# A change to a kernel

A Trainium2 kernel in raw Bass. Each change is traced through the code before it is run; then its result is given, and at the end why.

## The inputs

From the reference program:

~~~python
D_MODEL = 1024
BATCH = 1
SEQ = 512
DEPTH = 2
HEAD_DIM = 64
N_HEADS_MOBA = 8
N_HEADS_DIL = 8
N_HEADS_EVEN = N_HEADS_MOBA + N_HEADS_DIL
EVEN_WIDTH = N_HEADS_EVEN * HEAD_DIM
MOBA_BLOCK = 256
MOBA_TOPK = 3
MOBA_Q_CHUNK = 32
DIL_PAIRS = ((128, 1), (512, 4), (2048, 16))
N_HEADS_DIFF = 8
DIFF_HEAD_DIM = 64
DIFF_WIDTH = N_HEADS_DIFF * 2 * DIFF_HEAD_DIM
DIFF_Q_BLOCK = 128
DIFF_EPS = 1e-5
D_FF = 2816
CONV_WIDTH = 3
ROPE_THETA = 10000.0
NORM_EPS = 1e-6
N_EVEN = (DEPTH + 1) // 2
N_ODD = DEPTH // 2
f32 = jnp.float32
RET_HEADS = 4
RET_QK_DIM = 128
RET_V_DIM = 256
MLSTM_HEADS = 4
MLSTM_QK_DIM = 128
MLSTM_V_DIM = 256
CONV_WIDTH_2 = 4
CHUNK = 128
D_FF_2 = -(-8 * D_MODEL // (3 * 256)) * 256
ROPE_BASE = 10000.0
NORM_EPS_2 = 1e-5
DEEPNORM_ALPHA = (2 * DEPTH) ** 0.25
DEEPNORM_BETA = (8 * DEPTH) ** -0.25
RET_QK = RET_HEADS * RET_QK_DIM
RET_V = RET_HEADS * RET_V_DIM
ML_QK = MLSTM_HEADS * MLSTM_QK_DIM
ML_V = MLSTM_HEADS * MLSTM_V_DIM
def setup_inputs(seed=0):
    out = dict(first_inputs(seed))
    for name, value in second_inputs(seed + 1).items():
        if name != "x":
            out[name + "_2"] = value
    return out
def setup_inputs(seed=0):
    import zlib
    import numpy as np
    out = dict(_drawn_inputs(seed))
    spreads = {}
    factors = {'odd_lambda_q1': 3.726,
     'odd_lambda_k2': 8.0,
     'b_merge_2': 8.0,
     'conv_b_2': 8.0,
     'ret_norm_g_2': 36.179,
     'mlstm_norm_g_2': 34.876}
    for name, (base, spread) in spreads.items():
        noise = np.random.default_rng([zlib.crc32(name.encode()), seed]).standard_normal(out[name].shape)
        drawn = base * np.exp(spread * noise) if base else spread * noise
        out[name] = __import__('jax').numpy.asarray(drawn.astype(out[name].dtype))
    for name, factor in factors.items():
        out[name] = (out[name] * factor).astype(out[name].dtype)
    return out
~~~

## The kernel

This version passes the check below. Parts that the changes do not touch are left out, as marked.

~~~python
import math
from contextlib import ExitStack
import numpy as np
import concourse.bass as bass
from concourse import mybir
from concourse.alu_op_type import AluOpType as ALU
F32 = mybir.dt.float32
F32R = mybir.dt.float32r
BF16 = mybir.dt.bfloat16
ACT = mybir.ActivationFunctionType
AX_X = mybir.AxisListType.X
P = 128
S = 512
D = 1024
DT = D // P
TB = S // P
D_FF = 2816
FT = D_FF // P
# ... lines 19 to 22 left out
DEPTH = 2
ALPHA = (2 * DEPTH) ** 0.25
# ... lines 25 to 50 left out
    def fm(name, layer, k, c0, c1):
        for c in range(c0, c1, 256):
            for k0 in range(0, k // P, 4):
                out.append((name, layer, k0, min(4, k // P - k0), c, 256))
# ... lines 55 to 91 left out
RAW, HL = 3, 4
SUMSQ, SUM, SPREAD, SPARE = 4, 5, 6, 7
ON_POOL = 6
# ... lines 95 to 102 left out
        if flow not in self.sems:
# ... lines 104 to 107 left out
    def mark(self, flow, *keys, by=1):
        self.count[flow] = self.count.get(flow, 0) + by
        for key in keys:
            self.at[flow, key] = self.count[flow]
        return self.sem(flow), by
    def after(self, flow, key):
        value = self.at.get((flow, key), 0)
        assert value or not self.final, (flow, key)
        return self.sem(flow), value
class Counting:
    def matmul(self, *a, **k):
        return self
# ... lines 120 to 124 left out
        self.engine, self.passed = engine, {}
    def wait_ge(self, sem, value):
        if value > self.passed.get(sem.name, 0):
            self.passed[sem.name] = value
            self.engine.wait_ge(sem, value)
class Memory:
    def __init__(self, nc, banks):
        self.banks = banks
        self.bank = [banks[:, b * S:(b + 1) * S] for b in range(8)]
# ... lines 134 to 138 left out
        self.h_hi = at("h_hi", [P, DT, S], F32R, h)
        self.h_lo = at("h_lo", [P, DT, S], F32R, h + 16 * K)
# ... lines 141 to 143 left out
        self.scr = [at(f"scratch{i}", [P, S], F32, big + 88 * K + 2 * K * i) for i in range(4)]
# ... lines 145 to 152 left out
        self.ones = small("ones", P)
        self.eps = small("eps", 2)
        self.masks = small("masks_bf16", 6 * P, BF16)
        self.stats = small("stats", 256)
        self.scr += [small(f"scratch{4 + i}", S) for i in range(2)]
        self.r_bc = small("inverse_rms", S)
        self.tally = small("diagonals", S)
# ... lines 160 to 162 left out
        for st in "ed":
# ... lines 164 to 172 left out
        self.hid_hi = [at(f"hid_hi_{i}", [P, FT, S], F32R, big) for i in range(4)]
        self.hid_lo = [at(f"hid_lo_{i}", [P, FT, S], F32R, big + 44 * K) for i in range(4)]
# ... lines 175 to 191 left out
        self.mix_hi = two("mix_hi", [P, DT, S], F32R, 0)
        self.mix_lo = two("mix_lo", [P, DT, S], F32R, 16 * K)
    def p(self, name, i=0, n=1):
        return self.par[:, PARAMS[name][0] + i:PARAMS[name][0] + i + n]
    def mask_row(self, g, width):
        return self.scr[4 + g // (DT // 2)][:, S - width:S]
    def bank_pair(self, b, width):
        return self.banks[:, b * S:(b + 2) * S].rearrange("p (c s) -> p c s", c=2)[:, :, 0:width]
    def col_pair(self, m, what, i):
        return self.stats[:, 16 * (m % 8):16 * (m % 8) + 32].rearrange("p (c k) -> p c k", c=2)[:, :, 4 * what + i]
    def col(self, m, what, i=0, n=1):
        return self.stats[:, 16 * (m % 8) + 4 * what + i:16 * (m % 8) + 4 * what + i + n]
f32 = lambda ap: ap.bitcast(F32)
every_column = lambda column: column.to_broadcast([P, P])
table = lambda tables, name: tables[:, TABLES[name][0]:sum(TABLES[name])]
HEAD_BATCHES = {5: (0, 3), 8: (3, 6), 10: (6, 8)}
# ... lines 208 to 220 stand in the diff
    def tm(self, beside):
        for panel in range(2):
            for n in range(DT // 2):
                self.next_unit()
                if n == DT // 2 - 1:
                    yield panel
                next(beside, None)
        for _ in beside:
            pass
# ... lines 230 to 254 left out
def pe_program(e, fl, m):
    w = Once(e)
    mark, after, bank = fl.mark, fl.after, m.bank
    freed = [None] * 8
    at = {"unit": 0, "turn": 0}
    def bank_is_free(b):
        if freed[b]:
            w.wait_ge(*after(*freed[b]))
    def unit_is_split():
        u = at["unit"]
        at["unit"] += 1
# ... lines 266 to 272 stand in the diff
            f0 = tile0 + 2 * panel
            kt = 0
            while kt < k_tiles:
                u = unit_is_split()
# ... lines 277 to 282 stand in the diff
                    for step, (wt, a) in enumerate(((wh, hi), (wh, lo), (wl, hi))):
                        for j, b in enumerate(banks):
                            if kt == 0 and step == 0:
                                bank_is_free(b)
                            mm = e.matmul(bank[b][:, :], wt[:, k, j * P:(j + 1) * P], a[:, kt, :],
                                          start=kt == 0 and step == 0, stop=kt == k_tiles - 1 and step == 2)
                    kt += 1
                mm.then_inc(*mark("gemm", ("unit", u), *[("tile", st, f0 + j) for j in range(2) if kt == k_tiles]))
# ... lines 291 to 296 stand in the diff
                after_panel()
    def gemm_tm(st, hi, lo, ready, evacuated, beside):
        for panel in range(2):
            for kt0 in range(0, DT, 2):
                u = unit_is_split()
                wh = m.w_hi[u % HL][:, :].rearrange("p (k c) -> p k c", k=2)
                wl = m.w_lo[u % HL][:, :].rearrange("p (k c) -> p k c", k=2)
                for k in range(2):
                    kt = kt0 + k
                    w.wait_ge(*after(ready[0], (ready[2], kt)))
                    w.wait_ge(*after(ready[1], (ready[2], kt)))
                    for pair in ((0, 1), (2, 3)):
                        for step, (a, wt) in enumerate(((hi, wh), (lo, wh), (hi, wl))):
                            for t in pair:
                                if kt == 0 and step == 0:
                                    bank_is_free(t)
                                mm = e.matmul(bank[t][:, :], a[:, kt, t * P:(t + 1) * P], wt[:, k, :],
# ... lines 314 to 318 left out
                if kt != DT - 1:
                    mm.then_inc(*mark("gemm", ("unit", u)))
                next(beside, None)
        for _ in beside:
            pass
    def keep_clock(n):
        w.wait_ge(*after("masks", 0))
        bank_is_free(SPARE)
        for _ in range(n):
            e.matmul(bank[SPARE][:, :], m.ident_bf, m.causal_t_bf, start=True, stop=True)
    def sum_square(tile, first, last, *keys):
        w.wait_ge(*after("small_in", 2))
        bank_is_free(SUMSQ)
        for tb in range(TB):
# ... lines 333 to 338 stand in the diff
        for f in (6, 7):
            w.wait_ge(*after("squared", (st, f)))
            sum_square(m.scr[4 + f % 2], False, f == 7, (st, f))
        freed[SUMSQ] = ("root", st)
    def spread_columns(b, first):
        for tb in range(TB):
            mm = e.matmul(bank[b][:, tb * P:(tb + 1) * P], every_column(m.stats[:, first + tb:first + tb + 1]), m.ident[:, :],
                          start=tb == 0, stop=True, skip_group_check=True)
        return mm
    def spread_inverse(st):
        w.wait_ge(*after("r_col", st))
        bank_is_free(SPREAD)
        spread_columns(SPREAD, 208).then_inc(*mark("spread", st))
    def spread_for_products(st):
        spread_inverse(st)
        freed[SPREAD] = ("r_bc", st)
    def attention(st):
# ... lines 356 to 400 left out
        def head_squares(n):
# ... lines 402 to 405 left out
            for tb in range(TB):
                mm = e.matmul(bank[b][:, tb:tb + 1], m.scr[4 + n % 2][:, tb * P:(tb + 1) * P], m.ones[:, 0:1],
# ... lines 408 to 427 left out
        ready = ("h_hi", "h_lo", st)
        if st == "e":
            gemm_fm("eq", DT, DT, m.h_hi, m.h_lo, ready, lambda f: ("rope_t", ("eq", f)),
                    after_panel=lambda: (flush_squares(st), spread_for_products(st)))
        else:
            gemm_fm("dq", DT, DT, m.h_hi, m.h_lo, ready, lambda f: ("rope_t", ("dq", f)),
                    beside=lambda: flush_squares(st), after_panel=lambda: spread_for_products(st))
# ... lines 435 to 437 left out
        for what, g, i in attention_steps(st):
# ... lines 439 to 448 left out
            elif what == "finish_next":
                for _ in finishing:
                    pass
                finishing = finish_heads(g, i)
        return lambda: [None for _ in finishing]
    def ffn(tag, st, conv):
        ready = ("h_hi", "h_lo", st)
        for panel in range(FT // 2):
            first = conv and panel == 0
            gemm_fm("g" + tag, 2, DT, m.h_hi, m.h_lo, ready, lambda f: ("gate_in" if conv else "gate_act", (tag, f)), 2 * panel,
# ... lines 459 to 495 stand in the diff
        ready = ("h_hi", "h_lo", st)
        def products(kind, h, score_banks, prepare_banks):
            if kind == "m":
                b = prepare_banks[h % 2]
                w.wait_ge(*after("row_max", L))
                w.wait_ge(*after("tables_in", "select" + L))
                bank_is_free(b)
# ... lines 503 to 557 left out
        for kt in range(DT):
# ... lines 559 to 561 left out
        freed[GB] = ("row_z", L)
# ... lines 563 to 566 left out
        for tb in range(TB):
            e.transpose(bank[6][:, tb * 4:tb * 4 + 4], m.row[2][layer][R, tb * P:(tb + 1) * P], m.ident[R, R])
        w.wait_ge(*after("row_floor", L))
        for tb in range(TB):
            t1 = e.transpose(bank[6][:, 16 + tb * 4:20 + tb * 4], m.row[0][layer][R, tb * P:(tb + 1) * P], m.ident[R, R])
        t1.then_inc(*mark("row_columns", L))
        freed[6] = ("floor", L)
        gemm_tm("mv" + L, m.h_hi, m.h_lo, ready, lambda panel, t: ("v_act" if t % 2 else "v_dve", ("m" + L, panel, t)), begin("m"))
        finish("m")
        def gated(kind, name):
# ... lines 577 to 587 left out
            for panel in range(DT // 2):
                gemm_fm(name + L, 2, DT, m.h_hi, m.h_lo, ready, lambda f: ("out_gate", (kind + L, f)), 2 * panel)
# ... lines 590 to 592 left out
        gated("r", "rg")
        for panel in range(DT // 2):
            gemm_fm("ga" + L, 2, DT, m.h_hi, m.h_lo, ready, lambda f: ("merge_gate", ("r" + L, f)), 2 * panel)
            gemm_fm("pr" + L, 2, DT, m.z_hi[layer], m.z_lo[layer], ("z_hi", "z_lo", "r" + L), lambda f: ("merged_r", (L, f)), 2 * panel)
        gated("m", "mo")
# ... lines 598 to 604 stand in the diff
    assert at["unit"] == N_UNITS
def act_program(e, fl, m, x_in):
    w = Once(e)
    mark, after, bank, scr, stats = fl.mark, fl.after, m.bank, m.scr, m.stats
    at = {"unit": 0, "split": 0}
    def split_unit():
        u = at["split"]
        if u < N_UNITS:
            n = UNITS[u][3] * UNITS[u][5]
            w.wait_ge(*after(f"raw_landed{u % RAW}", u))
            if u >= HL:
                w.wait_ge(*after("gemm", ("unit", u - HL)))
            e.activation(m.w_hi[u % HL][:, 0:n], m.raw[u % RAW][:, 0:n], ACT.Copy).then_inc(*mark("w_hi", u))
# ... lines 618 to 622 left out
    walk = Panels(next_unit)
    def square(st, f):
        if f == 0:
            e.activation(m.tally[:, :], m.x[:, 0, :], ACT.Square).then_inc(*mark("squared", (st, 0)))
            return
        if f >= 3:
            w.wait_ge(*after("tally", (st, f - 2)))
        e.activation(scr[4 + f % 2][:, :], m.x[:, f, :], ACT.Square).then_inc(*mark("squared", (st, f)))
    def root(st, eps, summed):
        w.wait_ge(*after("sumsq", summed))
        e.activation(stats[:, 208:212], bank[SUMSQ][:, 0:TB], ACT.Sqrt, bias=m.eps[:, eps:eps + 1],
                     scale=1.0 / D).then_inc(*mark("root", st))
# ... lines 635 to 642 stand in the diff
                    e.activation(m.h_hi[:, f, :], m.x[:, f, :], ACT.Copy, scale=m.p(gain, f)).then_inc(*mark("h_hi", (st, f)))
            for f, _ in tiles:
                w.wait_ge(*after("x_new", (gemm, f)))
                square(st, f)
    def attention(st):
# ... lines 648 to 719 left out
        for _ in walk.fm(DT, DT):
# ... lines 721 to 725 left out
        for panel in walk.tm(early_scores()):
            for t in (1, 3):
                w.wait_ge(*after("gemm", ("tm", st + "v", panel, t)))
                e.activation(v[:, t, panel * 512:(panel + 1) * 512], bank[t][:, :], ACT.Copy,
                             scale=stats[:, 208 + t:209 + t]).then_inc(*mark("v_act", (st, panel, t)))
# ... lines 731 to 749 left out
        for f, _ in tiles:
            w.wait_ge(*after(made, (tag, f)))
            e.activation(m.hid_hi[int(tag)][:, f, :], scr[2 + f % 2][:, :], ACT.Copy).then_inc(*mark("hid_hi", (tag, f)))
    def conv_ffn(tag, st):
        def last_tap(f, channels, t):
            e.activation(scr[t][:, :], scr[4 + f % 2][:, :], ACT.Identity, bias=m.p("fconv_b" + tag, channels),
                         scale=m.p("fconv_w" + tag, 2 * 2 * FT + channels)).then_inc(*mark("last_tap", (tag, channels)))
# ... lines 757 to 765 left out
        for panel in range(FT // 2):
            first = panel == 0
# ... lines 768 to 771 left out
            for tiles in walk.fm(2, DT, 2 * panel):
                for f, _ in tiles:
                    w.wait_ge(*after("value_in", (tag, f)))
                    if f >= 2:
                        w.wait_ge(*after("hid_lo", (tag, f - 2)))
                    last_tap(f, FT + f, 2 + f % 2)
                hidden(tag, tiles, "hid")
    def ffn(tag):
        for panel in range(FT // 2):
            for tiles in walk.fm(2, DT, 2 * panel):
                for f, b in tiles:
                    w.wait_ge(*after("gemm", ("tile", "g" + tag, f)))
                    if f >= 2:
                        w.wait_ge(*after("value_in", (tag, f - 2)))
# ... lines 786 to 805 stand in the diff
            for j in range(2):
                c0 = (2 * panel + j) * width
                copy = e.activation(dst[:, t, c0:c0 + DV], bank[t][:, j * DV:(j + 1) * DV], ACT.Copy)
            copy.then_inc(*mark("v_act", (key, panel, t)))
    def outputs(kind, h):
        for tb in range(TB):
            c = h * TB + tb
            w.wait_ge(*after("outputs", (kind + L, h, tb)))
            e.activation(m.tm[kind][layer][:, tb, h * DV:(h + 1) * DV], bank[4 + tb][:, 0:DV],
                         ACT.Copy).then_inc(*mark("out_row", (kind + L, h, tb)))
            if kind == "m":
                e.activation(stats[:, 48 + c:49 + c], bank[4 + tb][:, DV:DV + 1],
                             ACT.Copy).then_inc(*mark("out_den", (kind + L, h, tb)))
    def gates(h, b):
# ... lines 820 to 823 left out
        for sb in range(TB):
            bias = stats[:, 64 + sb * NH2 + h:65 + sb * NH2 + h]
# ... lines 826 to 843 left out
        for panel in range(DT // 2):
            for tiles in walk.fm(2, DT, 2 * panel):
                for f, b in tiles:
                    w.wait_ge(*after("gemm", ("tile", ("rg" if kind == "r" else "mo") + L, f)))
# ... lines 848 to 855 left out
    def merge_gates(kind, panel):
        for tiles in walk.fm(2, DT, 2 * panel):
            for f, b in tiles:
                w.wait_ge(*after("gemm", ("tile", ("ga" if kind == "r" else "gb") + L, f)))
# ... lines 860 to 863 left out
                e.activation(scr[f % 2][:, :], bank[b][:, :], ACT.Sigmoid,
                             bias=m.p("b_merge" + L, (kind == "m") * DT + f)).then_inc(*mark("merge_gate", (kind + L, f)))
# ... lines 866 to 877 left out
    for n, st in enumerate("ed"):
        rest = attention(st)
# ... lines 880 to 886 left out
    for layer in range(DEPTH):
        L = str(layer)
        for tiles in walk.fm(DT, DT):
            for f, b in tiles:
                w.wait_ge(*after("gemm", ("tile", "qk" + L, f)))
# ... lines 892 to 895 left out
        for panel in walk.tm(iter(())):
# ... lines 897 to 900 left out
        e.activation(stats[:, 32:48], stats[:, 0:32].rearrange("p (c two) -> p c two", two=2)[:, :, 1], ACT.Sqrt,
                     bias=m.eps[:, 1:2]).then_inc(*mark("head_root", "r" + L))
        R = slice(0, NH2)
        z, _, a_row, _ = [t[layer] for t in m.row]
# ... lines 905 to 912 left out
        e.activation(tmp, tmp, ACT.Ln, bias=m.ones[R, 0:1]).then_inc(*mark("row_ln", L))
        for tiles in walk.fm(DT, DT):
            for f, b in tiles:
                w.wait_ge(*after("gemm", ("tile", "mqk" + L, f)))
# ... lines 917 to 919 left out
            for f, _ in tiles:
# ... lines 921 to 923 left out
                e.activation(scr[f % 2][:, :], scr[2 + f % 2][:, :], ACT.Identity, bias=m.p("mconv_b" + L, f),
                             scale=m.p("mconv_w" + L, 3 * DT + f)).then_inc(*mark("mqk_tap3", (L, f)))
# ... lines 926 to 931 left out
        for panel in walk.tm(early_gates()):
# ... lines 933 to 938 left out
        e.activation(stats[:, 32:48], stats[:, 32:48], ACT.Sqrt).then_inc(*mark("head_root", "m" + L))
        gated("r", ACT.Silu)
        for panel in range(DT // 2):
            merge_gates("r", panel)
            for _ in walk.fm(2, DT, 2 * panel):
                pass
        gated("m", ACT.Sigmoid)
        for panel in range(DT // 2):
            merge_gates("m", panel)
            for tiles in walk.fm(2, DT, 2 * panel):
# ... lines 949 to 959 stand in the diff
    at = {"unit": 0, "split": 0}
    swapped = []
    def split_unit():
        u = at["split"]
        if u < N_UNITS:
            n = UNITS[u][3] * UNITS[u][5]
            w.wait_ge(*after("w_hi", u))
            e.tensor_tensor(m.w_lo[u % HL][:, 0:n], m.raw[u % RAW][:, 0:n], f32(m.w_hi[u % HL][:, 0:n]),
                            ALU.subtract).then_inc(*mark("w_lo", u))
            at["split"] += 1
    def next_unit():
        while at["split"] < min(at["unit"] + HL, N_UNITS):
            split_unit()
        at["unit"] += 1
    walk = Panels(next_unit)
    def inverse_root(st):
# ... lines 976 to 990 stand in the diff
                               ALU.mult, ALU.subtract).then_inc(*mark("h_lo", (st, f)))
    def add_swapped():
        for key, f, dst, sin in swapped:
            sw = scr[2 + f % 2]
            w.wait_ge(*after(f"halves_swapped{f % 2}", (key, f)))
            e.tensor_tensor(sw[:, :], sw[:, :], sin, ALU.mult).then_inc(*mark("sin", (key, f)))
            w.wait_ge(*after("sin", (key, f)))
            e.tensor_tensor(dst, dst, sw[:, :], ALU.add).then_inc(*mark("roped", (key, f)))
# ... lines 999 to 1001 left out
        for f, _ in tiles:
# ... lines 1003 to 1006 left out
    def attention(st):
        q, k, v, prob, prob_t = m.q[st], m.k[st], m.v[st], m.prob[st], m.prob_t[st]
        results = 2 if st == "e" else 1
        def rope(key, dst, scale, beside, first):
            for tiles in walk.fm(DT, DT, beside=beside):
                if first:
                    first()
                    first = None
                for f, b in tiles:
                    w.wait_ge(*after("gemm", ("tile", key, f)))
# ... lines 1017 to 1145 left out
        for panel in walk.tm(early_scores()):
# ... lines 1147 to 1186 left out
            w.wait_ge(*after("gemm", ("tile", gemm + tag, f)))
# ... lines 1188 to 1194 left out
        for f, _ in tiles:
# ... lines 1196 to 1198 left out
    def conv_ffn(tag, st):
        for panel in range(FT // 2):
# ... lines 1201 to 1203 left out
            for tiles in walk.fm(2, DT, 2 * panel):
                scaled("value_in", tag, "v", st, tiles)
                taps(tag, tiles, FT, 2)
                for f, _ in tiles:
# ... lines 1208 to 1210 left out
                    e.tensor_tensor(t[:, :], t[:, :], scr[f % 2][:, :], ALU.mult).then_inc(*mark("hid", (tag, f)))
                hidden_low(tag, tiles)
    def ffn(tag):
        for panel in range(FT // 2):
            for _ in walk.fm(2, DT, 2 * panel):
                pass
            for tiles in walk.fm(2, DT, 2 * panel):
                for f, b in tiles:
                    w.wait_ge(*after("gemm", ("tile", "v" + tag, f)))
                    w.wait_ge(*after("gate_act", (tag, f)))
                    if f >= 2:
                        w.wait_ge(*after("hid_hi", (tag, f - 2)))
                        w.wait_ge(*after("hid_lo", (tag, f - 2)))
# ... lines 1224 to 1253 stand in the diff
            w.wait_ge(*after("gemm", ("tm", ("rv" if key == L else "mv") + L, panel, t)))
            for j in range(2):
                c0 = (2 * panel + j) * width
                copy = e.tensor_copy(dst[:, t, c0:c0 + DV], bank[t][:, j * DV:(j + 1) * DV])
            copy.then_inc(*mark("v_dve", (key, panel, t)))
    def products(kind, h, score_banks, prepare_banks):
        if kind == "m":
# ... lines 1261 to 1263 left out
            e.tensor_tensor(m.r_bc[:, :], bank[prepare_banks[h % 2]][:, :], m.causal_t_bf, ALU.add).then_inc(*mark("gate_mask", (L, h)))
# ... lines 1265 to 1300 left out
    def normalise_heads(kind):
# ... lines 1302 to 1304 left out
        for c in range(NH2 * TB):
            h, tb = c // TB, c % TB
# ... lines 1307 to 1337 left out
    def gated(kind):
        late = []
        def z_tiles():
            for f in late:
# ... lines 1342 to 1346 left out
                gain = m.p(("ret_g" if kind == "r" else "ml_g") + L, f)
# ... lines 1348 to 1354 left out
        for panel in range(DT // 2):
# ... lines 1356 to 1360 left out
        for _ in walk.fm(2, DT, 2 * panel):
            pass
        for tiles in walk.fm(2, DT, 2 * panel):
            for f, b in tiles:
                w.wait_ge(*after("gemm", ("tile", "pr" + L, f)))
# ... lines 1366 to 1368 left out
    def merge_mlstm(panel):
        for _ in walk.fm(2, DT, 2 * panel):
            pass
        for tiles in walk.fm(2, DT, 2 * panel):
            for f, b in tiles:
                w.wait_ge(*after("gemm", ("tile", "pm" + L, f)))
# ... lines 1375 to 1379 left out
            for f, _ in tiles:
                t = scr[2 + f % 2]
                w.wait_ge(*after("merged_m", (L, f)))
                e.tensor_tensor(t[:, :], t[:, :], m.y_ret[layer][:, f, :], ALU.add).then_inc(*mark("mix_sum", (L, f)))
            for f, _ in tiles:
                w.wait_ge(*after("mix_hi", (L, f)))
                e.tensor_tensor(m.mix_lo[layer][:, f, :], scr[2 + f % 2][:, :], f32(m.mix_hi[layer][:, f, :]),
                                ALU.subtract).then_inc(*mark("mix_lo", (L, f)))
# ... lines 1388 to 1391 left out
        low_part("e", f, "even_norm")
    w.wait_ge(*after("params_in", 0))
    w.wait_ge(*after("small_in", 2))
    w.wait_ge(*after("masks_in", 0))
# ... lines 1396 to 1404 stand in the diff
        if f < DT:
            w.wait_ge(*after("x_new", ("dn1", f)))
            e.scalar_tensor_tensor(m.x[:, f, :], m.x[:, f, :], m.p("final_norm", f), bank[SPREAD][:, :],
                                   ALU.mult, ALU.mult).then_inc(*mark("x_normed", ("r0", f)))
        if f:
            g = f - 1
            w.wait_ge(*after("h_hi", ("r0", g)))
            e.tensor_tensor(m.h_lo[:, g, :], m.x[:, g, :], f32(m.h_hi[:, g, :]), ALU.subtract).then_inc(*mark("h_lo", ("r0", g)))
    for layer in range(DEPTH):
        L = str(layer)
        rope = m.rope2[layer]
        turned = lambda f: (m.rq if f < NH2 else m.rk)[layer][:, f % NH2, :]
        for tiles in walk.fm(DT, DT):
            times_cos(L, tiles, turned, rope, "rope_copy")
        for panel in walk.tm(begin("r")):
# ... lines 1420 to 1423 left out
        for tiles in walk.fm(DT, DT):
# ... lines 1425 to 1429 left out
        for panel in walk.tm(begin("m")):
# ... lines 1431 to 1440 left out
        e.scalar_tensor_tensor(wide, den, 1e-5, den, ALU.mult, ALU.mult).then_inc(*mark("den_squared", L))
        w.wait_ge(*after("den_squared", L))
        e.tensor_tensor(stats[:, 32:48], stats[:, 0:32].rearrange("p (c two) -> p c two", two=2)[:, :, 1], wide,
                        ALU.add).then_inc(*mark("m_var", L))
        normalise_heads("m")
        gated("r")
        for panel in range(DT // 2):
            merge_ret(panel)
# ... lines 1449 to 1459 stand in the diff
    gains = PARAMS["subln"][0]
    def tally_squares(st):
        for f in range(1, ON_POOL):
            w.wait_ge(*after("squared", (st, f)))
# ... lines 1464 to 1482 stand in the diff
    e.dma_start(m.ident[:, :], table(tables, "ident")).then_inc(*mark("small_in", 1, by=16))
    e.dma_start(m.eps[:, :], table(tables, "eps")).then_inc(*mark("small_in", 2, by=16))
    for f in range(DT):
        w.wait_ge(*after(f"x_in{f}", 0))
    e.dma_start(m.masks_f32[:, :], table(tables, "masks")).then_inc(*mark("masks_in", 0, by=16))
    tally_squares("e")
    for n, st in enumerate("ed"):
        if n:
            w.wait_ge(*after("gemm", ("tile", "dn0", DT - 1)))
        e.dma_start(m.rope[st][:, :], table(tables, "rope64")).then_inc(*mark("tables_in", ("rope", st), by=16))
        if st == "e":
            w.wait_ge(*after("sumsq", ("e", 7)))
# ... lines 1495 to 1498 left out
        tally_squares("r0" if n else "d")
    for layer in range(DEPTH):
        L = str(layer)
        w.wait_ge(*after("gemm", ("tile", f"dn{1 + layer}", DT - 1)))
        e.dma_start(m.rope2[layer][:, :], table(tables, "rope128")).then_inc(*mark("tables_in", by=16))
        e.dma_start(m.decay[layer][:, :, :], table(tables, "decay")).then_inc(
# ... lines 1505 to 1514 stand in the diff
    at = {"unit": 0, "split": 3, "load": 0}
    def load_unit():
        u = at["load"]
        if u < N_UNITS:
            n = UNITS[u][3] * UNITS[u][5]
# ... lines 1520 to 1530 left out
    walk = Panels(next_unit)
    def swap(key, copied, half, before):
        for tiles in walk.fm(DT, DT):
            for f, _ in tiles:
# ... lines 1535 to 1540 left out
                for p0 in range(0, P, half):
                    p1 = p0 ^ half
                    d = e.dma_start(scr[2 + i][p0:p0 + half, :], scr[i][p1:p1 + half, :])
                    last = [(key, f)] if p0 + half == P else []
                    d.then_inc(*mark(f"halves_swapped{i}", *last, by=16))
    def through(tiles, k_tiles):
        for _ in walk.fm(tiles, k_tiles):
            pass
    for _ in range(2 * RAW):
        load_unit()
    for st in "ed":
        swap(st + "q", "rope_t", HD // 2, None)
        swap(st + "k", "rope_t", HD // 2, st + "q")
        for _ in walk.tm(iter(())):
# ... lines 1555 to 1558 left out
    for layer in range(DEPTH):
        swap(str(layer), "rope_copy", DK // 2, None)
        for _ in walk.tm(iter(())):
            pass
        through(DT, DT)
        for _ in walk.tm(iter(())):
            pass
        for _ in range(7):
# ... lines 1567 to 1573 left out
def build(nc, weights, params, tables, x_in, y_out):
    with ExitStack() as ctx:
        m = Memory(nc, ctx.enter_context(nc.psum_tensor("banks", [P, 8 * S], F32)))
        fl = Flows(lambda name: ctx.enter_context(nc.semaphore(name)))
# ... lines 1578 to 1587 left out
        for engine in (on_pe, on_act, on_dve, on_pool, on_sp):
# ... lines 1589 to 1636 left out
    for name, layer, k0, nk, c, w in weight_units():
# ... lines 1638 to 1643 left out
    tiles = lambda v: v.reshape(-1, P).T
    put("even_norm", tiles(a["even_norm"][0]))
    put("odd_norm", tiles(a["odd_norm"][0]))
# ... lines 1647 to 1650 left out
        L = str(l)
        put("ffn_norm" + L, tiles(a["ffn_norm"][l]))
# ... lines 1653 to 1675 left out
~~~

## The check

Each version is built for the chip and then run in the instruction-level simulator with its race detector on. The run must end, and the outputs must be finite and agree with the reference within bounds. A version can fail by a data race, a semaphore race, a deadlock, NaN or inf, wrong values, a read of memory that it has not written, or a refusal by the build. The simulator fills memory that was never written with NaN and refuses most reads of bytes that still belong to an earlier tile. The race detector takes semaphore waits and drains, with what follows from them, as order. Queue order serves between TensorE's matmuls and transposes, except in the row-tile case below; on another engine it does not order a compute instruction's write after an earlier compute instruction's read, whatever the distance. It also counts as data races, when nothing orders them, two engines on one PSUM bank and 32-partition quadrant, reads included; two matmuls from different row tiles of one tiling mode into one bank and quadrant; and two Pool instructions in which different Q7 cores both read or both write the same 16 partitions, the cores being counted from each operand's start partition. A wait on an engine's compute instruction covers its earlier compute instructions. Most reads of SBUF or PSUM bytes last written under another tensor's name are refused, padding included.

## Change 1, to the kernel above

~~~diff
--- before.py
+++ after.py
@@ -208,13 +208,16 @@
 class Panels:
     def __init__(self, next_unit):
         self.next_unit, self.turn = next_unit, 0
-    def fm(self, tiles, k_tiles, tile0=0, beside=None):
+    def fm(self, tiles, k_tiles, tile0=0, beside=None, in_third=None):
         for panel in range(tiles // 2):
             for _ in range(-(-k_tiles // 4)):
                 self.next_unit()
                 if beside:
                     beside()
                     beside = None
+                if in_third and panel == 2:
+                    in_third()
+                    in_third = None
             f, b = tile0 + 2 * panel, 2 * (self.turn % 2)
             self.turn += 1
             yield (f, b), (f + 1, b + 1)
@@ -266,7 +269,8 @@
         w.wait_ge(*after("w_hi", u))
         w.wait_ge(*after("w_lo", u))
         return u
-    def gemm_fm(st, tiles, k_tiles, hi, lo, ready, evacuated, tile0=0, beside=None, after_panel=None):
+    def gemm_fm(st, tiles, k_tiles, hi, lo, ready, evacuated, tile0=0, beside=None, after_panel=None,
+                in_third=None, split_end=False):
         for panel in range(tiles // 2):
             banks = [2 * (at["turn"] % 2), 2 * (at["turn"] % 2) + 1]
             at["turn"] += 1
@@ -277,6 +281,14 @@
                 nk = UNITS[u][3]
                 wh = m.w_hi[u % HL][:, 0:nk * 256].rearrange("p (k c) -> p k c", k=nk)
                 wl = m.w_lo[u % HL][:, 0:nk * 256].rearrange("p (k c) -> p k c", k=nk)
+                if split_end and panel == tiles // 2 - 1 and kt + nk == k_tiles:
+                    for j, b in enumerate(banks):
+                        for k in range(nk):
+                            for step, (wt, a) in enumerate(((wh, hi), (wh, lo), (wl, hi))):
+                                mm = e.matmul(bank[b][:, :], wt[:, k, j * P:(j + 1) * P], a[:, kt + k, :],
+                                              start=False, stop=k == nk - 1 and step == 2)
+                        mm.then_inc(*mark("gemm", ("tile", st, f0 + j), *[("unit", u)] * j))
+                    break
                 for k in range(nk):
                     w.wait_ge(*after(ready[0], (ready[2], kt)))
                     w.wait_ge(*after(ready[1], (ready[2], kt)))
@@ -291,6 +303,9 @@
                 if beside:
                     beside()
                     beside = None
+                if in_third and panel == 2:
+                    in_third()
+                    in_third = None
             for j, b in enumerate(banks):
                 freed[b] = evacuated(f0 + j)
             if after_panel and panel == 0:
@@ -333,6 +348,11 @@
             mm = e.matmul(bank[SUMSQ][:, tb:tb + 1], tile[:, tb * P:(tb + 1) * P], m.ones[:, 0:1],
                           start=first and tb == 0, stop=last, skip_group_check=True)
         mm.then_inc(*mark("sumsq", *keys))
+    def token_sums(tile, col, first, last):
+        for tb in range(TB):
+            mm = e.matmul(bank[SUMSQ][:, col + tb:col + tb + 1], tile[:, tb * P:(tb + 1) * P], m.ones[:, 0:1],
+                          start=first and tb == 0, stop=last, skip_group_check=True)
+        return mm
     def flush_squares(st):
         w.wait_ge(*after("tally", (st, ON_POOL - 1)))
         sum_square(m.tally, True, False, (st, "tally"))
@@ -459,37 +479,45 @@
                     beside=(lambda: flush_squares(st)) if first else None,
                     after_panel=(lambda: spread_for_products(st)) if first else None)
             gemm_fm("v" + tag, 2, DT, m.h_hi, m.h_lo, ready, lambda f: ("value_in", (tag, f)), 2 * panel)
-        gemm_fm("dn" + tag, DT, FT, m.hid_hi[int(tag)], m.hid_lo[int(tag)], ("hid_hi", "hid_lo", tag), lambda f: ("x_new", ("dn" + tag, f)))
+        gemm_fm("dn" + tag, DT, FT, m.hid_hi[int(tag)], m.hid_lo[int(tag)], ("hid_hi", "hid_lo", tag), lambda f: ("x_new", ("dn" + tag, f)),
+                in_third=None if conv else lambda: centre("r" + str(int(tag) - 1), "dn" + tag), split_end=tag != "0")
+    def centre(st, gemm):
+        w.wait_ge(*after("tally", (gemm, 3)))
+        bank_is_free(SUM)
+        e.matmul(bank[SUM][:, :], m.ones[:, :], m.tally[:, :], start=True, stop=True).then_inc(*mark("x_sum", st))
+        freed[SUM] = ("centre", st)
     for layer, st in enumerate("ed"):
         rest = attention(st)
         gemm_fm(st + "o", DT, DT, m.o_hi[st], m.o_lo[st], ("o_hi", "o_lo", st), lambda f: ("x_new", (st + "o", f)), beside=rest)
         ffn(str(layer), f"f{layer}", True)
     flush_squares("r0")
-    keep_clock(9)
+    keep_clock(3)
     spread_inverse("r0")
     freed[SPREAD] = ("x_normed", ("r0", DT - 1))
-    keep_clock(12)
-    def layer_norm(st, last, clock_after):
-        w.wait_ge(*after("tally", (last, ON_POOL - 1)))
+    keep_clock(6)
+    def layer_norm(st, gemm, clock_after):
+        w.wait_ge(*after("sq_pool", (st, 5)))
+        bank_is_free(SUMSQ)
+        token_sums(m.scr[0], 0, True, False)
+        w.wait_ge(*after("tally", (gemm, 6)))
+        token_sums(m.tally, TB, False, False)
+        w.wait_ge(*after("centred_sq", (st, 6)))
+        token_sums(m.scr[1], 0, False, False)
+        w.wait_ge(*after("x_new", (gemm, 7)))
+        token_sums(m.x[:, 7, :], TB, False, True).then_inc(*mark("sumsq", (st, "sum")))
+        keep_clock(1)
+        w.wait_ge(*after("centred_sq", (st, 7)))
+        token_sums(m.scr[2], 0, False, True).then_inc(*mark("sumsq", (st, "squares")))
+        freed[SUMSQ] = ("var", st)
+        w.wait_ge(*after("mean", st))
         bank_is_free(SUM)
-        e.matmul(bank[SUM][:, :], m.ones[:, :], m.tally[:, :], start=True, stop=False)
-        for f in (6, 7):
-            w.wait_ge(*after("x_new", (last, f)))
-            mm = e.matmul(bank[SUM][:, :], m.ones[:, :], m.x[:, f, :], start=False, stop=f == 7)
-        mm.then_inc(*mark("x_sum", st))
-        keep_clock(10)
-        squares = m.scr + [m.r_bc, m.tally]
-        for n, (f, flow) in enumerate(((3, "centred_sq"), (0, "sq_pool"), (4, "sq_dve"), (6, "sq_dve"))):
-            keep_clock(2)
-            w.wait_ge(*after(flow, (st, f)))
-            sum_square(squares[f], n == 0, n == 3, (st, f))
-        freed[SUM] = ("centred", (st, DT - 1))
-        freed[SUMSQ] = ("root", st)
-        keep_clock(9)
+        spread_columns(SUM, 212).then_inc(*mark("mean_row", st))
+        freed[SUM] = ("recentred", (st, 3))
+        keep_clock(2)
         spread_inverse(st)
         freed[SPREAD] = ("x_normed", (st, DT - 1))
         if clock_after:
-            keep_clock(12)
+            keep_clock(6)
     for layer in range(DEPTH):
         L = str(layer)
         st = "r" + L
@@ -598,7 +626,8 @@
         for panel in range(DT // 2):
             gemm_fm("gb" + L, 2, DT, m.h_hi, m.h_lo, ready, lambda f: ("merge_gate", ("m" + L, f)), 2 * panel)
             gemm_fm("pm" + L, 2, DT, m.z_hi[layer], m.z_lo[layer], ("z_hi", "z_lo", "m" + L), lambda f: ("merged_m", (L, f)), 2 * panel)
-        gemm_fm("wo" + L, DT, DT, m.mix_hi[layer], m.mix_lo[layer], ("mix_hi", "mix_lo", L), lambda f: ("x_new", ("wo" + L, f)))
+        gemm_fm("wo" + L, DT, DT, m.mix_hi[layer], m.mix_lo[layer], ("mix_hi", "mix_lo", L), lambda f: ("x_new", ("wo" + L, f)),
+                in_third=lambda: centre("u" + L, "wo" + L), split_end=True)
         layer_norm("u" + L, "wo" + L, True)
         ffn(str(2 + layer), "u" + L, False)
         layer_norm("r" + str(layer + 1), f"dn{2 + layer}", layer < DEPTH - 1)
@@ -635,8 +664,12 @@
     def copy_inverse(st):
         w.wait_ge(*after("spread", st))
         e.activation(m.r_bc[:, :], bank[SPREAD][:, :], ACT.Copy).then_inc(*mark("r_bc", st))
+    def load_root_table():
+        e.activation(stats[:, 248:249], m.ones[:, 0:1], ACT.Sqrt)
     def residual(gemm, st, k_tiles, gain, beside=None):
         for tiles in walk.fm(DT, k_tiles, beside=beside):
+            if not gain and tiles[0][0] == DT - 2:
+                load_root_table()
             if gain:
                 for f, _ in tiles:
                     w.wait_ge(*after("x_new", (gemm, f)))
@@ -786,20 +819,39 @@
                     e.activation(scr[f % 2][:, :], bank[b][:, :], ACT.Silu).then_inc(*mark("gate_act", (tag, f)))
             for tiles in walk.fm(2, DT, 2 * panel):
                 hidden(tag, tiles, "value_in")
-        for _ in walk.fm(DT, FT):
-            pass
-    def layer_norm(st, gain, shift, split):
-        squares = scr + [m.r_bc, m.tally]
+    def layer_norm(st, gemm, k_tiles, shift, split):
+        def centre():
+            load_root_table()
+            w.wait_ge(*after("x_sum", st))
+            e.activation(m.r_bc[:, :], bank[SUM][:, :], ACT.Copy, scale=-2.0 / D).then_inc(*mark("centre", st))
+        def centred_square(f, s):
+            e.activation(scr[s][:, :], m.x[:, f, :], ACT.Square).then_inc(*mark("centred_sq", (st, f)))
+        for tiles in walk.fm(DT, k_tiles, in_third=centre):
+            if tiles[0][0] == 4:
+                for f in range(4):
+                    w.wait_ge(*after("centred", (st, f)))
+                    centred_square(f, f)
+        for f in (4, 5):
+            w.wait_ge(*after("x_new", (gemm, f)))
+            centred_square(f, f)
+        for f in (6, 7):
+            w.wait_ge(*after("x_new", (gemm, f)))
+            w.wait_ge(*after("sq_pool", (st, f - 5)))
+            centred_square(f, f - 5)
+        w.wait_ge(*after("sumsq", (st, "sum")))
+        e.activation(stats[:, 212:216], bank[SUMSQ][:, TB:2 * TB], ACT.Copy, scale=-1.0 / D).then_inc(*mark("mean", st))
+        e.activation(stats[:, 216:220], bank[SUMSQ][:, TB:2 * TB], ACT.Square, scale=1.0 / D).then_inc(*mark("mean_sq", st))
+        w.wait_ge(*after("var", st))
+        e.activation(stats[:, 208:212], stats[:, 220:224], ACT.Sqrt, bias=m.eps[:, 1:2]).then_inc(*mark("root", st))
+        w.wait_ge(*after("mean_row", st))
+        e.activation(m.r_bc[:, :], bank[SUM][:, :], ACT.Copy).then_inc(*mark("mean_copy", st))
+        if split:
+            for f in range(DT):
+                w.wait_ge(*after("x_normed", (st, f)))
+                e.activation(m.h_hi[:, f, :], m.x[:, f, :], ACT.Identity, bias=m.p(shift, f)).then_inc(*mark("h_hi", (st, f)))
         for f in range(DT):
-            w.wait_ge(*after("centred", (st, f)))
-            e.activation(squares[f][:, :], m.x[:, f, :], ACT.Square).then_inc(*mark("centred_sq", (st, f)))
-        root(st, 1, (st, 6))
-        for f in range(DT):
-            w.wait_ge(*after("x_normed", (st, f)))
-            if split:
-                e.activation(m.h_hi[:, f, :], scr[f % 4][:, :], ACT.Identity,
-                             bias=m.p(shift, f)).then_inc(*mark("h_hi", (st, f)))
-            e.activation(m.x[:, f, :], scr[f % 4][:, :], ACT.Identity, bias=m.p(shift, f)).then_inc(*mark("x_shifted", (st, f)))
+            w.wait_ge(*after("h_lo" if split else "x_normed", (st, f)))
+            e.activation(m.x[:, f, :], m.x[:, f, :], ACT.Identity, bias=m.p(shift, f)).then_inc(*mark("x_shifted", (st, f)))
     def keep_odd(dst, key, panel, width):
         for t in (1, 3):
             w.wait_ge(*after("gemm", ("tm", ("rv" if key == L else "mv") + L, panel, t)))
@@ -949,11 +1001,9 @@
                 for f, _ in tiles:
                     w.wait_ge(*after("mix_sum", (L, f)))
                     e.activation(m.mix_hi[layer][:, f, :], scr[2 + f % 2][:, :], ACT.Copy).then_inc(*mark("mix_hi", (L, f)))
-        for _ in walk.fm(DT, DT):
-            pass
-        layer_norm("u" + L, "ln1_g" + L, "ln1_b" + L, True)
+        layer_norm("u" + L, "wo" + L, DT, "ln1_b" + L, True)
         ffn(str(2 + layer))
-        layer_norm("r" + str(layer + 1), "ln2_g" + L, "ln2_b" + L, layer < DEPTH - 1)
+        layer_norm("r" + str(layer + 1), f"dn{2 + layer}", FT, "ln2_b" + L, layer < DEPTH - 1)
 def dve_program(e, fl, m):
     w = Once(e)
     mark, after, bank, scr, stats = fl.mark, fl.after, m.bank, m.scr, m.stats
@@ -976,15 +1026,32 @@
         r_col = stats[:, 208:212]
         w.wait_ge(*after("root", st))
         e.reciprocal(r_col, r_col).then_inc(*mark("r_col", st))
-    def residual(gemm, st, k_tiles, scale, gain=None, beside=None):
+    def residual(gemm, st, k_tiles, gain=None, beside=None):
         for tiles in walk.fm(DT, k_tiles, beside=beside):
             for f, b in tiles:
                 w.wait_ge(*after("gemm", ("tile", gemm, f)))
-                e.scalar_tensor_tensor(m.x[:, f, :], m.x[:, f, :], scale, bank[b][:, :],
-                                       ALU.mult, ALU.add).then_inc(*mark("x_new", (gemm, f)))
+                e.tensor_tensor(m.x[:, f, :], m.x[:, f, :], bank[b][:, :], ALU.add).then_inc(*mark("x_new", (gemm, f)))
             if gain:
                 for f, _ in tiles:
                     low_part(st, f, gain)
+    def centred_residual(gemm, st, k_tiles):
+        def centre():
+            w.wait_ge(*after("centre", st))
+            for f in range(4):
+                w.wait_ge(*after("x_new", (gemm, f)))
+                e.tensor_tensor(m.x[:, f, :], m.x[:, f, :], m.r_bc[:, :], ALU.add).then_inc(*mark("centred", (st, f)))
+            for f in range(4, DT):
+                e.scalar_tensor_tensor(m.x[:, f, :], m.x[:, f, :], ALPHA, m.r_bc[:, :],
+                                       ALU.mult, ALU.add).then_inc(*mark("prepared", (st, f)))
+        for tiles in walk.fm(DT, k_tiles, in_third=centre):
+            for f, b in tiles:
+                w.wait_ge(*after("gemm", ("tile", gemm, f)))
+                if f < 4:
+                    e.scalar_tensor_tensor(m.x[:, f, :], m.x[:, f, :], ALPHA, bank[b][:, :],
+                                           ALU.mult, ALU.add).then_inc(*mark("x_new", (gemm, f)))
+                else:
+                    w.wait_ge(*after("prepared", (st, f)))
+                    e.tensor_tensor(m.x[:, f, :], m.x[:, f, :], bank[b][:, :], ALU.add).then_inc(*mark("x_new", (gemm, f)))
     def low_part(st, f, gain):
         w.wait_ge(*after("h_hi", (st, f)))
         e.scalar_tensor_tensor(m.h_lo[:, f, :], m.x[:, f, :], m.p(gain, f), f32(m.h_hi[:, f, :]),
@@ -1224,30 +1291,29 @@
                     e.tensor_tensor(scr[2 + f % 2][:, :], bank[b][:, :], scr[f % 2][:, :],
                                     ALU.mult).then_inc(*mark("value_in", (tag, f)))
                 hidden_low(tag, tiles)
-    def layer_norm(st, last, gain, shift, split):
-        squares = scr + [m.r_bc, m.tally]
-        w.wait_ge(*after("x_sum", st))
-        for f in range(DT):
-            w.wait_ge(*after("x_new", (last, f)))
-            e.scalar_tensor_tensor(m.x[:, f, :], bank[SUM][:, :], -1.0 / D, m.x[:, f, :],
-                                   ALU.mult, ALU.add).then_inc(*mark("centred", (st, f)))
-        for f in (4, 6):
-            w.wait_ge(*after("centred_sq", (st, f + 1)))
-            e.tensor_tensor(squares[f][:, :], squares[f][:, :], squares[f + 1][:, :], ALU.add).then_inc(*mark("sq_dve", (st, f)))
+    def layer_norm(st, gain, shift, split):
+        def recentre(f):
+            e.tensor_tensor(m.x[:, f, :], m.x[:, f, :], bank[SUM][:, :], ALU.add).then_inc(*mark("recentred", (st, f)))
+        w.wait_ge(*after("sumsq", (st, "squares")))
+        w.wait_ge(*after("mean_sq", st))
+        e.scalar_tensor_tensor(stats[:, 220:224], bank[SUMSQ][:, 0:TB], 1.0 / D, stats[:, 216:220],
+                               ALU.mult, ALU.subtract).then_inc(*mark("var", st))
         inverse_root(st)
+        w.wait_ge(*after("mean_row", st))
+        for f in (0, 1):
+            recentre(f)
         w.wait_ge(*after("spread", st))
         for f in range(DT + 1):
+            if f in (1, 2):
+                recentre(f + 1)
             if f < DT:
-                if f >= 4:
-                    w.wait_ge(*after("x_shifted", (st, f - 4)))
-                    if split:
-                        w.wait_ge(*after("h_lo", (st, f - 4)))
-                e.scalar_tensor_tensor(scr[f % 4][:, :], m.x[:, f, :], m.p(gain, f), bank[SPREAD][:, :],
+                w.wait_ge(*after("recentred" if f < 4 else "recentred_pool", (st, f)))
+                e.scalar_tensor_tensor(m.x[:, f, :], m.x[:, f, :], m.p(gain, f), bank[SPREAD][:, :],
                                        ALU.mult, ALU.mult).then_inc(*mark("x_normed", (st, f)))
             if f and split:
                 g = f - 1
                 w.wait_ge(*after("h_hi", (st, g)))
-                e.scalar_tensor_tensor(m.h_lo[:, g, :], scr[g % 4][:, :], m.p(shift, g), f32(m.h_hi[:, g, :]),
+                e.scalar_tensor_tensor(m.h_lo[:, g, :], m.x[:, g, :], m.p(shift, g), f32(m.h_hi[:, g, :]),
                                        ALU.add, ALU.subtract).then_inc(*mark("h_lo", (st, g)))
     def keep_even(dst, key, panel, width):
         for t in (0, 2):
@@ -1396,9 +1462,9 @@
     e.tensor_copy(m.masks[:, :], m.masks_f32[:, :]).then_inc(*mark("masks", 0))
     for n, st in enumerate("ed"):
         rest = attention(st)
-        residual(st + "o", f"f{n}", DT, 1.0, f"ffn_norm{n}", rest)
+        residual(st + "o", f"f{n}", DT, f"ffn_norm{n}", rest)
         conv_ffn(str(n), f"f{n}")
-        residual(f"dn{n}", "r0" if n else "d", FT, 1.0, None if n else "odd_norm")
+        residual(f"dn{n}", "r0" if n else "d", FT, None if n else "odd_norm")
     inverse_root("r0")
     w.wait_ge(*after("spread", "r0"))
     for f in range(DT + 1):
@@ -1449,11 +1515,11 @@
         gated("m")
         for panel in range(DT // 2):
             merge_mlstm(panel)
-        residual("wo" + L, "u" + L, DT, ALPHA)
-        layer_norm("u" + L, "wo" + L, "ln1_g" + L, "ln1_b" + L, True)
+        centred_residual("wo" + L, "u" + L, DT)
+        layer_norm("u" + L, "ln1_g" + L, "ln1_b" + L, True)
         ffn(str(2 + layer))
-        residual(f"dn{2 + layer}", "r" + str(layer + 1), FT, ALPHA)
-        layer_norm("r" + str(layer + 1), f"dn{2 + layer}", "ln2_g" + L, "ln2_b" + L, layer < DEPTH - 1)
+        centred_residual(f"dn{2 + layer}", "r" + str(layer + 1), FT)
+        layer_norm("r" + str(layer + 1), "ln2_g" + L, "ln2_b" + L, layer < DEPTH - 1)
 def pool_program(e, fl, m, params, tables):
     w = Once(e)
     mark, after, scr = fl.mark, fl.after, m.scr
@@ -1464,19 +1530,31 @@
             if f > 1:
                 w.wait_ge(*after("tally", (st, f - 1)))
             e.tensor_tensor(m.tally[:, :], m.tally[:, :], scr[4 + f % 2][:, :], ALU.add).then_inc(*mark("tally", (st, f)))
-    def tally_x(last):
-        for f in range(1, ON_POOL):
-            w.wait_ge(*after("x_new", (last, f)))
+    def layer_norm(st, gemm):
+        for f in (1, 2, 3):
+            w.wait_ge(*after("x_new", (gemm, f)))
             if f > 1:
-                w.wait_ge(*after("tally", (last, f - 1)))
+                w.wait_ge(*after("tally", (gemm, f - 1)))
             e.tensor_tensor(m.tally[:, :], m.x[:, 0, :] if f == 1 else m.tally[:, :], m.x[:, f, :],
-                            ALU.add).then_inc(*mark("tally", (last, f)))
-    def add_squares(st):
-        for f in (1, 2):
+                            ALU.add).then_inc(*mark("tally", (gemm, f)))
+        def add_square(f):
             w.wait_ge(*after("centred_sq", (st, f)))
             if f > 1:
-                w.wait_ge(*after("sq_pool", (st, "first")))
-            e.tensor_tensor(scr[0][:, :], scr[0][:, :], scr[f][:, :], ALU.add).then_inc(*mark("sq_pool", (st, "first" if f == 1 else 0)))
+                w.wait_ge(*after("sq_pool", (st, f - 1)))
+            e.tensor_tensor(scr[0][:, :], scr[0][:, :], scr[f][:, :], ALU.add).then_inc(*mark("sq_pool", (st, f)))
+        for f in (1, 2, 3):
+            add_square(f)
+        w.wait_ge(*after("x_sum", st))
+        w.wait_ge(*after("x_new", (gemm, 5)))
+        e.tensor_tensor(m.tally[:, :], m.x[:, 4, :], m.x[:, 5, :], ALU.add).then_inc(*mark("tally", (gemm, 5)))
+        for f in (4, 5):
+            add_square(f)
+        w.wait_ge(*after("x_new", (gemm, 6)))
+        w.wait_ge(*after("tally", (gemm, 5)))
+        e.tensor_tensor(m.tally[:, :], m.tally[:, :], m.x[:, 6, :], ALU.add).then_inc(*mark("tally", (gemm, 6)))
+        w.wait_ge(*after("mean_copy", st))
+        for f in range(4, DT):
+            e.tensor_tensor(m.x[:, f, :], m.x[:, f, :], m.r_bc[:, :], ALU.add).then_inc(*mark("recentred_pool", (st, f)))
     e.dma_start(m.par[:, 0:gains], params[:, 0:gains]).then_inc(*mark("gains_in", 0, by=16))
     e.dma_start(m.par[:, gains:], params[:, gains:]).then_inc(*mark("params_in", 0, by=16))
     e.dma_start(m.ones[:, :], table(tables, "ones")).then_inc(*mark("small_in", 0, by=16))
@@ -1505,10 +1583,8 @@
             *mark("tables_in", ("rope", L), ("decay", L), by=16))
         w.wait_ge(*after("headnorm", ("r" + L, NH2 * TB - 1)))
         e.dma_start(m.select, table(tables, "select")[0:NH2, :]).then_inc(*mark("tables_in", "select" + L, by=16))
-        tally_x("wo" + L)
-        add_squares("u" + L)
-        tally_x(f"dn{2 + layer}")
-        add_squares("r" + str(layer + 1))
+        layer_norm("u" + L, "wo" + L)
+        layer_norm("r" + str(layer + 1), f"dn{2 + layer}")
 def sp_program(e, fl, m, weights, y_out):
     w = Once(e)
     mark, after, scr = fl.mark, fl.after, m.scr
~~~

### Trace

1. Hunks in order.
   - `Panels.fm` gains `in_third`, called once in panel 2.
   - `gemm_fm` gains `in_third` and `split_end`. The last unit runs column tile by column tile, with its own tile marks.
   - `token_sums` writes four columns of `bank[SUMSQ]` (bank 4) from `col`.
   - PE `centre` puts the column sum of `m.tally` into bank 5 (SUM).
   - `keep_clock` counts shrink.
   - PE `layer_norm` is rewritten: squares in SUMSQ columns 0..3, sums in columns 4..7, the mean row spread into bank 5.
   - ACT gets `load_root_table` (stats column 248) and a new `layer_norm` over scr, stats 208..219 and `m.r_bc`.
   - DVE gets `residual` without a scale, `centred_residual`, and a `layer_norm` with `recentre`.
   - Pool gets one `layer_norm` for tally, squares and `recentred_pool`.
   - The call sites follow.

2. `in_third` position. For eight tiles there are four panels. With `DT` = 8, `-(-8 // 4)` = 2 units per panel; with `FT` = 22 it is 6 units. In `Panels.fm` the call falls at the first unit of panel 2, after the bodies for tiles 0..3. On PE it falls after the first unit of panel 2. Can this lock? Let U be that unit. ACT splits up to U+3, which asks at most for gemm unit U-1, then waits for `x_sum`. DVE splits its low parts likewise, then waits for `centre`. PE needs w_hi and w_lo of U, both made, then `tally` (gemm,3), which needs x_new 1..3, issued by DVE before its `centre`. The chain x_new → tally → x_sum → centre → DVE has no cycle.

3. `split_end`. For FT, kt runs 0,4,...,20, so the last unit has nk = 2 and 20+2 = 22. For DT it is kt = 4, nk = 4. `start=False` is right, since kt=0 of the same panel opened both banks. The `ready` waits are absent, but panel 0 already waited for every kt of that operand on PE. Tile f0 is marked after the j=0 loop, and `[("unit", u)] * j` adds the unit only at j=1, after all weight reads. DVE may then read bank b while PE writes bank b+1, and those are different banks. This closes.

4. Centring. Pool's tally reads x 0..3 and ends in `tally` 3; PE waits for it, ACT waits for `x_sum`, and DVE waits for `centre` before changing x 0..3. Tiles 4..7 are scaled by ALPHA with `r_bc` added as `prepared`, then the bank is added after the wait on `prepared`. The scale -2.0/D is only an estimate from four of eight tiles, and the later mean row corrects the residue. `mean_sq` uses the sums of the centred x (tally: 4+5+6, then x 7). Tiles 0..3 do not appear in these sums. Their sum after adding -2/D·sum4 per tile is sum4 - 4·2/D·sum4 over 128 partitions: 512 rows × 2/1024 = 1, so it cancels to zero. The arithmetic is consistent.

5. Scratch reuse. ACT squares f=0..3 into scr 0..3, f=4,5 into scr 4,5, then f=6 into scr[1] after `sq_pool` 1 and f=7 into scr[2] after `sq_pool` 2. Pool adds f=1..5 into scr[0], each waiting for its previous add. PE reads scr[0] after `sq_pool` 5. Pool rewrites `m.tally` for 4+5 only after `x_sum`. No overlap remains here.

6. Accumulation flags in SUMSQ. The first `token_sums(m.scr[0], 0, True, False)` has start at tb=0, which clears the bank's bits. Columns 0..3 are written; columns 4..7 from tally find clear bits and overwrite. scr[1] and scr[2] then add to columns 0..3, and x 7 adds to columns 4..7. As the Trainium skill's PSUM page states, a matmul without the first flag overwrites where the bit is clear, so the values are right.

7. Does anything hold PE off SUMSQ while ACT reads the sums? PE marks `sumsq` (st,"sum") on x 7's matmul. It then runs `keep_clock(1)` in bank 7, waits `after("centred_sq", (st, 7))`, and issues `token_sums(m.scr[2], 0, False, True)`, which writes bank 4, columns 0..3. ACT issues square 7, waits for `sumsq` "sum", then reads `bank[SUMSQ][:, TB:2 * TB]` for `mean` and again for `mean_sq`.
   - The edge ACT → PE is `centred_sq` 7, whose increment lies before both reads.
   - The edge PE → ACT is `sumsq` "sum", before PE's last four writes.
   - PE's wait on `mean` comes only after those four matmuls.
   - ACT reaches `mean` without waiting for "squares".
   So four PE writes and two ACT reads, all on 128 partitions of bank 4, have no order. Disjoint columns do not help: the Trainium skill's PSUM page says engines must be kept apart by bank and quadrant, not by address. `keep_clock(1)` is a delay, not an order. The suspicion stands, first at st = "u0".

8. Bank 5 after the spread. PE marks `mean_row`. ACT waits for `mean_row` and reads all of `bank[SUM]` into `m.r_bc` (`mean_copy`). DVE waits for `mean_row` and `recentre` reads `bank[SUM]` for f=0..3. DVE's other waits up to its last `recentre` are `sumsq` "squares", `root` (through `inverse_root`), `mean_sq`, `spread` and its own `recentred`. `root` is issued before `mean_copy` on ACT, so it does not cover it. ACT waits for no `recentred`. Two engines read one bank with no order, and reads against reads count. The Trainium skill's PSUM page lists a ScalarE read with a VectorE read among the measured collisions. This is a second instance.

9. Remaining places. DVE's `var` reads SUMSQ after "squares" and `mean_sq`, so it follows both ACT reads. `mean_copy` rewrites r_bc after x_new 7, which follows `prepared` 7. Pool touches no PSUM. Column 248 fits in the 256 stats columns. `x_shifted` follows `h_lo` when split. The keys match: `centre("r" + str(int(tag) - 1), ...)` gives r1 for tag "2", as on ACT and Pool. No missing key shows, so the `assert` in `after` should not fire.

10. Weighing. No cycle, no missing mark and no illegal operand was found, and the values agree. The first layer norm has PE writing bank 4 beside ACT's unguarded reads, and shortly after ACT and DVE both reading bank 5. Neither is ordered on any schedule. The forecast is a data race in the form of a PSUM bank conflict.

Verdict before the run: it fails with a data race (chance of passing: 4 in 100).

### Result

The version failed with a data race.

~~~text
PsumBankConflict: PSUM bank conflict (core 0): Activation READ(banks) and the earlier PE WRITE(banks) both use PSUM bank 4, partitions 0-31, and nothing orders them: the earlier instruction is PE instruction #7715 and engine Activation is only synchronized with PE instructions through #7710.
Prior Instruction I-19496 :  PE Matmult out=[dt.float32@banks_set+2051:[[4096, 128], [1, 1]]] in=[dt.float32@ones_69_set:[[128, 128], [1, 1]], dt.float32@scratch2_65_set+384:[[512, 128], [1, 128]]] start_tensor_calc=False stop_tensor_calc=True tile_size=(128, 128) tile_position=(0, 0)  update:S[sumsq]++1
Current Instruction I-4154 : ACT Activation wait:S[sumsq]>=16 out=[dt.float32@stats_72_set+212:[[256, 128], [1, 4]]] in=[dt.float32@banks_set+2052:[[4096, 128], [1, 4]], 0, -0.0009765625, 0] func=ActivationFunctionType.Copy  update:S[mean]++1
~~~

## Trying a fix

Step 7 found it: PE #7715, `token_sums(m.scr[2], 0, False, True)`, writes bank 4 beside ACT's `mean` read; `sumsq` >= 16 covers PE only through #7710. PE must wait for `mean_sq`, the later read. Step 8's bank 5 pair needs `recentre` held behind `mean_copy`.

~~~diff
--- before.py
+++ after.py
@@ -508,4 +508,5 @@
         keep_clock(1)
         w.wait_ge(*after("centred_sq", (st, 7)))
+        w.wait_ge(*after("mean_sq", st))
         token_sums(m.scr[2], 0, False, True).then_inc(*mark("sumsq", (st, "squares")))
         freed[SUMSQ] = ("var", st)
@@ -1301,4 +1302,5 @@
         inverse_root(st)
         w.wait_ge(*after("mean_row", st))
+        w.wait_ge(*after("mean_copy", st))
         for f in (0, 1):
             recentre(f)
~~~

Both ACT reads of bank 4 now precede PE's last sums, and ACT's read of bank 5 precedes every `recentre`; `recentred` 3 then frees that bank for both readers. ACT reaches `mean_sq` without "squares" and `mean_copy` without any `recentred`, so neither wait closes a cycle. A fault that the first message hid, in a left-out line or in the numerical bounds, remains possible, but the printed order of scratch, x and stats holds. Chance of passing: 84 in 100.

The patched version passed the check.

The run confirms that both added waits build and end without deadlock and that no race remains in the simulator; the patched version was not run on a chip. The first wait cures the reported race, and PE's last four sums no longer overlap ACT's two reads. The second wait, on `mean_copy`, mends step 8's place, but no run tested it alone. "PE must wait for `mean_sq`" is too strong: separate banks would also serve.

## Why change 1 failed

The rule comes from the check's text and the PSUM page of the Trainium skill: two engines on one bank and quadrant need an order, whatever the columns, and two reads count as well.

Before the change, in a layer norm ACT read SUMSQ only in `root`, after the last squares' mark, and DVE alone read the SUM bank.

A chip can be harmed: the PSUM page measured collisions between TensorE writes and ScalarE reads, at disjoint columns too. Once square 7 is done, nothing keeps PE's four writes and ACT's reads apart, so they can overlap (not run).

The trace in hindsight. The forecast of a data race was right. Step 7 decided it: it names the pair and the missing edge, since PE's wait on `mean` came after the four late writes. Its "first at st = "u0"" fits the count: five calls of `flush_squares` with three marks each give 15 earlier `sumsq` marks.

Step 8 is inexact in one place. Its list of DVE's other waits leaves out `h_hi` 0, which DVE passes before `recentre` of tile 3 when `split` is set. ACT issues `h_hi` 0 after `mean_copy`, so there only the reads for tiles 0 to 2 are unordered.

Step 8's second fault is real by the code: DVE's `recentre` and ACT's `mean_copy` both read bank 5 after `mean_row`. No run reported it. The pass also supports the way steps 2 to 5 closed their doubts on `in_third`, `split_end`, the centring and the scratch reuse, as their lines are unchanged.

To carry over. When a change packs two results into different columns of one PSUM bank, check that the engine reading the finished result is ordered against PE's later writes of the other, and against any other engine's reads of that bank, because the bank and quadrant count, not the columns.
